# A change to a kernel

A Trainium2 kernel in raw Bass. Each change is traced through the code before it is run; then its result is given, and at the end why.

## The inputs

From the reference program:

~~~python
D_MODEL = 1024
BATCH = 1
SEQ = 512
DEPTH = 2
GRID_W = 64
CTX_LEN = 256
N_EVEN = (DEPTH + 1) // 2
N_ODD = DEPTH // 2
FOURIER_GROUPS = 4
FOURIER_DIM = 128
FOURIER_WIDTH = FOURIER_GROUPS * FOURIER_DIM
NA_HEADS = 8
NA_HEAD_DIM = 64
NA_WIDTH = NA_HEADS * NA_HEAD_DIM
NA_KH_MAX = 8
NA_KW = 16
AB_IN = FOURIER_WIDTH + 3 * NA_WIDTH
AB_OUT = FOURIER_WIDTH + NA_WIDTH
DIFF_HEADS = 8
DIFF_HEAD_DIM = 64
DIFF_V_DIM = 2 * DIFF_HEAD_DIM
DIFF_QK_WIDTH = DIFF_HEADS * 2 * DIFF_HEAD_DIM
DIFF_V_WIDTH = DIFF_HEADS * DIFF_V_DIM
ROPE_THETA = 10000.0
Q_BLOCK = 128
MLP_HIDDEN = 4 * D_MODEL
NORM_EPS = 1e-6
SUBLN_EPS = 1e-5
NEG_INF = -1e30
kernel_name = 'hybrid_fourier_natten_diffattn_dit'
_drawn_inputs = setup_inputs
def setup_inputs(seed: int = 0) -> dict:
    key = jax.random.key(seed)
    ks = jax.random.split(key, 22)
    D = D_MODEL
    def nrm(k, shape, scale):
        return jax.random.normal(k, shape, jnp.float32) * scale
    return {
        'x': nrm(ks[0], (BATCH, SEQ, D), 1.0),
        'c': nrm(ks[1], (BATCH, D), 1.0),
        'ctx': nrm(ks[2], (BATCH, CTX_LEN, D), 1.0),
        'c_ctx': nrm(ks[3], (D,), 1.0),
        'w_mod': nrm(ks[4], (DEPTH, D, 6 * D), 0.5 * D ** -0.5),
        'b_mod': nrm(ks[5], (DEPTH, 6 * D), 0.02),
        'norm_mix_g': 1.0 + nrm(ks[6], (DEPTH, D), 0.02),
        'norm_mlp_g': 1.0 + nrm(ks[7], (DEPTH, D), 0.02),
        'w_mlp_in': nrm(ks[8], (DEPTH, D, MLP_HIDDEN), D ** -0.5),
        'w_mlp_out': nrm(ks[9], (DEPTH, MLP_HIDDEN, D), MLP_HIDDEN ** -0.5),
        'w_in_ab': nrm(ks[10], (N_EVEN, D, AB_IN), D ** -0.5),
        'w_out_ab': nrm(ks[11], (N_EVEN, AB_OUT, D), AB_OUT ** -0.5),
        'na_rpb': nrm(ks[12], (N_EVEN, NA_HEADS, 2 * NA_KH_MAX - 1, 2 * NA_KW - 1), 0.1),
        'w_qkv_diff': nrm(ks[13], (N_ODD, D, 2 * DIFF_QK_WIDTH + DIFF_V_WIDTH), D ** -0.5),
        'w_out_diff': nrm(ks[14], (N_ODD, DIFF_V_WIDTH, D), DIFF_V_WIDTH ** -0.5),
        'diff_lq1': nrm(ks[15], (N_ODD, DIFF_HEAD_DIM), 0.1),
        'diff_lk1': nrm(ks[16], (N_ODD, DIFF_HEAD_DIM), 0.1),
        'diff_lq2': nrm(ks[17], (N_ODD, DIFF_HEAD_DIM), 0.1),
        'diff_lk2': nrm(ks[18], (N_ODD, DIFF_HEAD_DIM), 0.1),
        'diff_subln_g': 1.0 + nrm(ks[19], (N_ODD, DIFF_V_DIM), 0.02),
        'final_norm_g': 1.0 + nrm(ks[20], (D,), 0.02),
    }
def setup_inputs(seed=0):
    import zlib
    import numpy as np
    out = dict(_drawn_inputs(seed))
    spreads = {}
    factors = {'norm_mix_g': 8.0,
     'norm_mlp_g': 4.524,
     'na_rpb': 8.0,
     'diff_lq1': 6.785,
     'diff_lk1': 8.0,
     'diff_lq2': 7.208,
     'diff_lk2': 200.0,
     'diff_subln_g': 200.0,
     'final_norm_g': 25.963}
    for name, (base, spread) in spreads.items():
        noise = np.random.default_rng([zlib.crc32(name.encode()), seed]).standard_normal(out[name].shape)
        drawn = base * np.exp(spread * noise) if base else spread * noise
        out[name] = jnp.asarray(drawn.astype(out[name].dtype))
    for name, factor in factors.items():
        out[name] = (out[name] * factor).astype(out[name].dtype)
    return out
~~~

## The kernel

This version passes the check below. Parts that the changes do not touch are left out, as marked.

~~~python
from contextlib import ExitStack, contextmanager
import numpy as np
import concourse.bass as bass
from concourse import mybir
F32 = mybir.dt.float32
F32R = mybir.dt.float32r
ALU = mybir.AluOpType
ACT = mybir.ActivationFunctionType
AX = mybir.AxisListType
P = 128
D = 1024
KT = D // P
LAT, CTX = 512, 256
TOK = LAT + CTX
NT = TOK // P
ROWS, COLS = 8, 64
HEADS, HD = 8, 64
HID_BLOCKS = 4
EPS, SUB_EPS = 1e-6, 1e-5
# ... lines 20 to 27 left out
SLOTS = 4
# ... lines 29 to 31 left out
PE_MODS = 12
RING = 4
# ... lines 34 to 41 left out
class Steps:
    def __init__(self, eng, sem):
        self.eng, self.sem, self.n = eng, sem, 0
    def wait(self, ins):
        ins.then_inc(self.sem, 1)
        self.n = self.n + 1
        self.eng.wait_ge(self.sem, self.n)
# ... lines 49 to 55 left out
def build(nc, t):
    ctx = ExitStack()
    with ctx:
        base = 16512
        def at(name, shape, dt, offset):
            return nc.alloc_sbuf_tensor_at(name, shape, dt, offset=offset)
        size = lambda *shape: int(np.prod(shape)) * 4
        x_at = base
        a_at = x_at + size(TOK, KT)
# ... lines 65 to 68 left out
        rest = con_at + 5632
# ... lines 70 to 79 left out
        def const(name, shape, dt=F32):
            o = c_off[0]
            c_off[0] += (size(*shape[1:]) + 31) // 32 * 32
            assert c_off[0] <= rest
            return at(name, shape, dt, o)
        ident = const("ident", [P, P])
# ... lines 86 to 92 left out
        eps_c = const("eps_c", [P, 2])
        stat = const("stat", [P, 64])
# ... lines 95 to 100 left out
        subg = const("subg", [P, 2])
        ctmp = at("ctmp", [P, KT, 2], F32, mod_at)
        mod_ring = at("mod_ring", [P, RING, 512], F32, mod_at)
        mod_acc = at("mod_acc", [P, 2, 512], F32, mod_at + size(RING, 512))
# ... lines 105 to 141 left out
        j_at = a_at
        o0_hi = at("o0_hi", [P, 4, TOK], F32R, a_at + size(8, TOK))
        o0_lo = at("o0_lo", [P, 4, TOK], F32R, a_at + size(12, TOK))
# ... lines 145 to 152 left out
        q_hi = [at(f"q_hi{i}", [P, TOK], F32R, qk_at[i]) for i in range(HPAIRS)]
        k_hi = [at(f"k_hi{i}", [P, TOK], F32R, qk_at[i] + size(TOK)) for i in range(HPAIRS)]
        last_at = j_at + 3 * size(2, TOK)
        q_lo = [at(f"q_lo{i}", [P, TOK], F32R, x_at + size(i, TOK) if i < 3 else last_at) for i in range(HPAIRS)]
# ... lines 157 to 163 stand in the diff
        v1 = at("v1", [P, NT, D], F32, rest + size(HEADS, LAT + TOK))
        cs_at = rest + size(HEADS, LAT + TOK) + size(NT, D)
        cosb = at("cosb", [P, LAT], F32, cs_at)
        sinb = at("sinb", [P, LAT], F32, cs_at + size(LAT))
        rt = at("rt", [P, 3, LAT], F32, cs_at + size(2, LAT))
        pair_at = [a_at, a_at + size(2, LAT + TOK)]
# ... lines 170 to 173 left out
        turn_at = a_at + size(4, LAT + TOK)
        aturn = [at(f"aturn{p}", [P, NT, 256], F32, turn_at + p * size(NT, 256)) for p in range(2)]
        o_raw = at("o_raw", [P, HEADS, LAT], F32, turn_at + 2 * size(NT, 256))
        assert turn_at + 2 * size(NT, 256) + size(HEADS, LAT) <= raw_at
        aprob = at("aprob", [P, 3, 2, TOK], F32, cs_at)
        l_at = cs_at + size(6, TOK)
        l_first = at("l_first", [P, 4 * HEADS], F32, l_at)
        l_eps = at("l_eps", [P, 4 * HEADS], F32, l_at + size(4 * HEADS))
        assert l_at + size(8 * HEADS) <= 229360
# ... lines 183 to 195 stand in the diff
            return ctx.enter_context(nc.semaphore(name))
        cond_in = sem("cond_in")
        consts_in = sem("consts_in")
# ... lines 199 to 201 left out
        oneh_in = sem("oneh_in")
# ... lines 203 to 209 left out
        mod_done = sem("mod_done")
        exp_c = sem("exp_c")
        cact_ok = sem("cact_ok")
        group_ok = sem("group_ok")
# ... lines 214 to 243 left out
        qk_out = sem("qk_out")
# ... lines 245 to 248 left out
        u_lo_s = sem("u_lo_s")
# ... lines 250 to 280 left out
        kl1 = sem("kl1")
        leps_ok = sem("leps_ok")
# ... lines 283 to 293 left out
        sub_mm = sem("sub_mm")
        sub_sqrt = sem("sub_sqrt")
        sub_rec = sem("sub_rec")
        sub_bc = sem("sub_bc")
        sub_t = sem("sub_t")
        sub_hi = sem("sub_hi")
# ... lines 300 to 317 left out
        def mod_banks(m):
            return (m, 2 + m) if m < 2 else (4, 5)
# ... lines 320 to 341 left out
        both = ((0, 0, LAT), (1, LAT, CTX))
# ... lines 343 to 368 left out
        def _(sp):
# ... lines 370 to 409 left out
            for u in range(FIRST["out0"]):
                load_unit(u + SLOTS, u % SLOTS)
                if u == FIRST["v0"]:
                    sp.wait_ge(unit_done, FIRST["v0"])
                    sp.wait_ge(mod_done, PE_MODS)
# ... lines 415 to 438 left out
            def mlp_loads(layer, b, mod, last=False):
                for i in range(16):
                    u = FIRST[f"mlp{layer}"] + i
                    load_unit(u + SLOTS + 16 * b, u % SLOTS)
                    if mod and i in MOD_AT[last]:
                        j, ks = MOD_AT[last][i]
# ... lines 445 to 450 left out
            sp.wait_ge(mod_done, 24)
            sp.dma_start(cosb[:], t["cos"]).then_inc(table_in, 16)
            sp.dma_start(sinb[:], t["sin"]).then_inc(table_in, 16)
            for u in range(FIRST["k1"], FIRST["out1"]):
# ... lines 455 to 462 stand in the diff
                mlp_loads(1, b, False)
            for i in range(16 - SLOTS):
                u = FIRST["mlp1"] + i
# ... lines 466 to 477 left out
        def _(pool):
# ... lines 479 to 488 left out
            def norm(i, nxt):
                if i:
                    low(nxt + AHEAD, (nxt + AHEAD) % SLOTS, 4)
                tok = part(i, 1)[3]
                for k in range(KT):
# ... lines 494 to 498 left out
                    nc.gpsimd.tensor_tensor(h_lo[:, k, tok], tmp_b[:, k % 2, tok], h_hi[:, k, tok].bitcast(F32),
                                            op=ALU.subtract).then_inc(h_made, 1)
# ... lines 501 to 521 left out
            def bias_low(hp, v):
                for i in range(2):
                    pool.wait_ge(bh_made, 6 * hp + 2 * v + i + 1)
                    nc.gpsimd.tensor_tensor(bias_lo[:, hp % 2, i, v], bias[:, hp % 2, i, v], bias_hi[i][v][:].bitcast(F32),
                                            op=ALU.subtract).then_inc(bl_made, 1)
            def heads_low(hp):
# ... lines 528 to 530 left out
                nc.gpsimd.tensor_tensor(q_lo[hp][:], q0[:, hp], q_hi[hp][:].bitcast(F32), op=ALU.subtract).then_inc(ql_made, 1)
                pool.wait_ge(kh_made, hp + 1)
                nc.gpsimd.tensor_tensor(k_lo[hp][:], k0[:, hp], k_hi[hp][:].bitcast(F32), op=ALU.subtract).then_inc(kl_made, 1)
            def out_low(j):
                hp, sl = j // 3, slice(256 * (j % 3), 256 * (j % 3) + 256)
                pool.wait_ge(oh_made, j + 1)
                nc.gpsimd.tensor_tensor(o0_lo[:, hp, sl], o0_raw[j % 2][:], o0_hi[:, hp, sl].bitcast(F32),
                                        op=ALU.subtract).then_inc(ol_made, 1)
# ... lines 539 to 573 left out
            def keys_low1(h):
# ... lines 575 to 578 left out
                ins.then_inc(kl1, 1)
# ... lines 580 to 617 left out
        def _(act):
# ... lines 619 to 637 left out
            def squares_part(i, m, j):
                x, _, cols, tok = part(i, j)
# ... lines 640 to 653 left out
            def h_high(i, j, k):
                _, v, _, tok = part(i, j)
# ... lines 656 to 687 left out
            def last_tail():
# ... lines 689 to 691 left out
                for m in range(4, KT):
                    squares_part(4, m, 1)
                    if m > 4:
                        nc.scalar.activation(x_gain[:, m - 5], xl[:, m, 256:LAT], ACT.Copy,
                                             scale=gains[:, 4, m:m + 1]).then_inc(gain_made, 1)
                norm_root(4, 1)
                act.wait_ge(norm_rows, 10)
                nc.scalar.activation(rows_last[:], ps[:, 7, 0:256], ACT.Copy).then_inc(rows_copied, 1)
# ... lines 700 to 729 left out
            nc.scalar.activation(ctmp[:], cond[:], ACT.Exp, scale=-1.0).then_inc(exp_c, 1)
            def half_rows(m):
# ... lines 732 to 735 left out
                nc.scalar.activation(mod_acc[:, m % 2], ps[:, bank], ACT.Copy).then_inc(half_out, 1)
# ... lines 737 to 765 left out
            for i in range(4):
# ... lines 767 to 770 left out
                for bank, c0, n in both if i < 3 else even:
                    ins = nc.scalar.activation(f_hi[:, i, c0:c0 + n], ps[:, 2 * f_pair(i) + bank, 0:n], ACT.Copy)
# ... lines 773 to 776 left out
            nc.scalar.activation(dft_hi[:], dft_raw[:], ACT.Copy).then_inc(dft_hi_s, 1)
            for name, dst, scale in (("q0", q0, -1.0 / 8), ("k0", k0, 1.0)):
                for i in range(4):
# ... lines 780 to 782 left out
                    for bank, c0, n in even:
                        ins = nc.scalar.activation(dst[:, i, c0:c0 + n], ps[:, 2 * (u % 2) + bank, 0:n],
                                                   ACT.Copy, scale=scale)
                    ins.then_inc(qk_out, 1)
# ... lines 787 to 792 stand in the diff
                                     ps[:, V_BANK[n % 6]], ACT.Copy).then_inc(u_hi_s, 1)
            for i in range(5):
                high_u(FIRST["dft"] + i + AHEAD)
            for g in range(4):
                act.wait_ge(unit_done, FIRST["dft"] + 4)
                nc.scalar.activation(y_hi[:, g, 0:LAT], ps[:, g], ACT.Copy).then_inc(y_hi_s, 1)
            for g in range(2):
                act.wait_ge(unit_done, FIRST["dft"] + 5)
                nc.scalar.activation(y_hi[:, 2 * g:2 * g + 2, LAT:TOK],
                                     ps[:, 6 + g].rearrange("p (g c) -> p g c", g=2), ACT.Copy).then_inc(y_hi_s, 1)
            for i in range(2):
                high_u(FIRST["v0"] + i + AHEAD)
            def queries_high(hp):
                if hp == 1:
                    act.wait_ge(unit_done, FIRST["out0"])
                nc.scalar.activation(q_hi[hp][:], q0[:, hp], ACT.Copy).then_inc(qh_made, 1)
            def keys_high(hp):
                nc.scalar.activation(k_hi[hp][:], k0[:, hp], ACT.Copy).then_inc(kh_made, 1)
            def bias_high(hp, v):
# ... lines 812 to 814 left out
                for i in range(2):
                    nc.scalar.activation(bias_hi[i][v][:], bias[:, hp % 2, i, v], ACT.Copy).then_inc(bh_made, 1)
            def exps0(g, i):
# ... lines 818 to 821 left out
                nc.scalar.activation(prob0[:, c, 0:w], ps[:, c, 0:w], ACT.Exp, scale=-1.0, bias=stat[:, c:c + 1],
                                     accum_out=stat[:, 4 + c:5 + c]).then_inc(e_made, 1)
            def spread_rows(j):
# ... lines 825 to 827 left out
                nc.scalar.activation(o0_raw[j % 2][:], ps[:, 6 + j % 2, 256:512], ACT.Copy).then_inc(rows_out, 1)
            def out_high(j):
                act.wait_ge(od_made, j + 1)
                nc.scalar.activation(o0_hi[:, j // 3, 256 * (j % 3):256 * (j % 3) + 256], o0_raw[j % 2][:],
                                     ACT.Copy).then_inc(oh_made, 1)
            act.wait_ge(mod_done, PE_MODS)
            nc.scalar.activation(ident_r[:], ident[:], ACT.Copy).then_inc(ident_ok, 1)
# ... lines 835 to 842 left out
            for n in range(NT):
                nc.scalar.activation(v0[:, n], ps[:, V0_BANK[n]], ACT.Copy).then_inc(v0_out, 1)
            for g in range(NTILES + 5):
                hp, t_ = g // NT, g % NT
# ... lines 847 to 870 left out
            for i in range(16):
# ... lines 872 to 874 left out
                if i < 8:
                    act.wait_ge(unit_done, u + 1)
                    nc.scalar.activation(k1[:, i, LAT:TOK], ps[:, 2 * (i % 3) + 1, 0:CTX], ACT.Copy).then_inc(kc_out, 1)
            def keys_high1(h):
                nc.scalar.activation(akh[h % 2][:], k1[:, h], ACT.Copy).then_inc(kh1, 1)
            for j in range(2):
                for i in range(4 - j):
                    high_u(FIRST["v1"] + 4 * j + i + AHEAD)
                if j == 0:
                    act.wait_ge(rope_done, 1)
                    act.wait_ge(unit_done, FIRST["v1"] + 4)
                    for n in range(NT):
                        nc.scalar.activation(v1[:, n, 0:512], ps[:, V1_BANK[0][n]], ACT.Copy).then_inc(v1_out, 1)
# ... lines 888 to 892 left out
            for n in range(0, NT, 2):
                act.wait_ge(v1_full, n + 1)
                nc.scalar.activation(v1[:, n, 512:D], ps[:, V1_BANK[1][n]], ACT.Copy).then_inc(v1_out, 1)
            def turned1(n, j):
                m = n // 2
                act.wait_ge(tr1, 2 * n + j + 1)
                if n % 2 == 0 and j == 0 and m >= 2:
                    act.wait_ge(pv1, m - 1)
                nc.scalar.activation(aturn[m % 2][:, 3 * j:3 * j + 3, P * (n % 2):P * (n % 2) + P],
                                     turn_ps.rearrange("p (c q) -> p c q", c=3), ACT.Copy).then_inc(th1, 1)
            def out_copy(m):
                act.wait_ge(pv1, m + 1)
                nc.scalar.activation(o_raw[:, m // 2, 256 * (m % 2):256 * (m % 2) + 256], out_ps,
                                     ACT.Copy).then_inc(o1, 1)
            def exps(n, i):
                act.wait_ge(m1, 2 * n + 2)
                if n >= 3 and i == 0:
                    act.wait_ge(tr1, 2 * n - 4)
                c = 16 + 2 * (n % 2) + i
                total = stat[:, 22 + n % 3:23 + n % 3] if i else l_first[:, n:n + 1]
# ... lines 913 to 938 stand in the diff
                if i < 4:
                    squares(3, i)
            tail(3, FIRST["mlp1"])
            mlp(1)
        @block.vector
        def _(dve):
            st = Steps(dve, dsteps)
            V = nc.vector
            tt = V.tensor_tensor
            def mod_step(k, target, vs):
                dve.wait_ge(mod_in[k % RING], target)
                w = mod_ring[:, k % RING]
                for v in range(vs):
                    if k == 0:
                        ins = V.tensor_scalar(mod_acc[:, v], w, cact[:, 0, v:v + 1], None, ALU.mult)
                    else:
                        dve.wait_ge(dsteps, st.n + 1 - vs)
# ... lines 956 to 959 left out
                dve.wait_ge(dsteps, st.n)
                dve.sem_inc(mod_used, 1)
                if k == KT - 1:
                    st.wait(V.tensor_copy(acc_hi[:, 0:vs], mod_acc[:, 0:vs]))
                    tt(acc_lo[:, 0:vs], mod_acc[:, 0:vs], acc_hi[:, 0:vs].bitcast(F32), op=ALU.subtract).then_inc(mod_summed, 1)
            def early_steps(m, ks):
                acc = early_acc[m % 2]
                for k in ks:
                    dve.wait_ge(big_in[2][k // 4], mod_slot(m)[1])
                    for v in range(2):
                        if k == 0:
                            ins = V.tensor_scalar(acc[:, v], mod_w[2][:, k], cact[:, 0, v:v + 1], None, ALU.mult)
                        else:
                            dve.wait_ge(dsteps, st.n - 1)
# ... lines 974 to 977 left out
                    if k % 4 == 3:
                        dve.wait_ge(dsteps, st.n)
                        dve.sem_inc(early_used, 1)
            def early_split(m):
                st.wait(V.tensor_copy(acc_hi[:], early_acc[m % 2][:]))
                tt(early_lo[m % 2][:], early_acc[m % 2][:], acc_hi[:].bitcast(F32), op=ALU.subtract).then_inc(mod_summed, 1)
            def extract(b, j, vs, m=None):
# ... lines 985 to 997 left out
                dve.wait_ge(dsteps, st.n)
                st.wait(V.tensor_reduce(modr[:, 0:vs], acc[:, 0:vs], AX.X, ALU.add))
# ... lines 1000 to 1002 left out
                ins.then_inc(mod_done, 1)
            def scales(i, halves=(0, 1)):
                m = 12 * (i // 2) + 2 * (1 + 3 * (i % 2))
                vs = 2 if i < 3 else 1
                for a in halves:
                    dve.wait_ge(mod_done, (2 + 2 * a, PE_MODS, 24, 24)[i])
                    st.wait(V.scalar_tensor_tensor(out=gs[:, i, 0:vs, 4 * a:4 * a + 4], in0=mods[:, m + a, 0:vs, :], scalar=1.0,
                                                   in1=gains[:, i, 4 * a:4 * a + 4].unsqueeze(1).broadcast_to([P, vs, 4]),
                                                   op0=ALU.add, op1=ALU.mult))
            def sum_squares(i, m):
# ... lines 1013 to 1016 left out
                else:
                    dve.wait_ge(sq_summed, WHOLE[i] + m)
                    tt(ssum[:, 0:n], ssum[:, 0:n], tmp_b[:, m % 2, 0:n], op=ALU.add).then_inc(sq_summed, 1)
            def sum_part(i, m, j):
                tok = part(i, j)[3]
# ... lines 1022 to 1025 left out
                tt(ssum[:, tok], ssum[:, tok], tmp_b[:, m % 2, tok], op=ALU.add).then_inc(sqp_summed[j], 1)
            def norm_root(i, j):
                c0, c1 = part(i, j)[3].start // P, part(i, j)[3].stop // P
                dve.wait_ge(norm_sqrt, 2 * i + j + 1)
                st.wait(V.reciprocal(stat[:, 48 + c0:48 + c1], stat[:, 40 + c0:40 + c1]))
# ... lines 1031 to 1033 left out
            def add_part(i, m, j):
# ... lines 1035 to 1042 left out
                V.scalar_tensor_tensor(out=x[:, m, cols], in0=ps[:, 2 * (u % 2) + j, 0:width(cols)],
                                       scalar=gate((i - 1) // 2, 2 if i % 2 else 5, v, m), in1=x[:, m, cols],
                                       op0=ALU.mult, op1=ALU.add).then_inc(x_added if j else first_added, 1)
            def t_part(i, j, k):
                x, v, cols, tok = part(i, j)
# ... lines 1048 to 1051 left out
                V.scalar_tensor_tensor(out=tmp_a[:, k % 2, tok], in0=x[:, k, cols], scalar=gs[:, i, v, k:k + 1],
                                       in1=ps[:, 6 + j, 0:width(cols)], op0=ALU.mult, op1=ALU.mult).then_inc(t_made, 1)
            def h_low(i, k):
                _, v, _, tok = part(i, 0)
# ... lines 1056 to 1058 left out
                V.scalar_tensor_tensor(out=h_lo[:, k, tok], in0=tmp_a[:, k % 2, tok], scalar=gate(i // 2, 3 * (i % 2), v, k),
                                       in1=h_hi[:, k, tok].bitcast(F32), op0=ALU.add, op1=ALU.subtract).then_inc(h_made, 1)
# ... lines 1061 to 1112 left out
            def result(j, k):
                cols = part(4, j)[2]
                V.scalar_tensor_tensor(out=out_t[:, k, cols], in0=xl[:, k, cols], scalar=gains[:, 4, k:k + 1],
                                       in1=ps[:, 6 + j, 0:width(cols)], op0=ALU.mult, op1=ALU.mult).then_inc(out_made, 1)
# ... lines 1117 to 1145 left out
            def hidden(layer, b, i):
# ... lines 1147 to 1154 left out
                st.wait(V.tensor_copy(hid_hi[:, i, 0:n], tmp_b[:, i % 2, 0:n]))
                tt(hid_lo[:, i, 0:n], tmp_b[:, i % 2, 0:n], hid_hi[:, i, 0:n].bitcast(F32),
                   op=ALU.subtract).then_inc(hid_made, 1)
# ... lines 1158 to 1184 left out
            st.wait(V.memset(cact_wide[:], 0.0))
            st.wait(V.memset(mod_acc[:, 0, 0:P], 1.0))
            st.wait(V.tensor_copy(ones_r[:], mod_acc[:, 0, 0:P]))
            V.memset(eps_c[:, 0:1], EPS)
            st.wait(V.memset(eps_c[:, 1:2], SUB_EPS))
            dve.sem_inc(ones_ok, 1)
            dve.wait_ge(exp_c, 1)
            st.wait(V.tensor_scalar(ctmp[:], ctmp[:], 1.0, None, ALU.add))
            st.wait(V.reciprocal(ctmp[:], ctmp[:]))
            st.wait(tt(cact[:], cond[:], ctmp[:], op=ALU.mult))
            V.tensor_copy(cact_wide[:, :, 0:2], cact[:]).then_inc(cact_ok, 1)
            def half_add(m):
                dve.wait_ge(half_turned, half_index(m) + 1)
                c = chunk_of(m)
                tt(mods[:, c], ps[:, mod_banks(m)[1], 0:8].rearrange("p (c v) -> p v c", v=2),
                   b_mod[:, c].unsqueeze(1).broadcast_to([P, 2, 4]), op=ALU.add).then_inc(mod_done, 1)
            dve.wait_ge(x_in, 32)
            tt(ssum[:, 0:LAT], xl[:, 0], xl[:, 0], op=ALU.mult).then_inc(sq_made, 1)
            tt(ssum[:, LAT:TOK], xc[:, 0], xc[:, 0], op=ALU.mult).then_inc(sq_summed, 1)
            sum_squares(0, 1)
            sum_squares(0, 2)
# ... lines 1206 to 1212 stand in the diff
            for m in (6, 7):
                for j in range(2):
                    sum_part(0, m, j)
            half_add(0)
            dve.wait_ge(lam_exp, 1)
            st.wait(V.scalar_tensor_tensor(out=lam_t[:, 4:5], in0=lam_t[:, 3:4], scalar=LAM_INIT,
                                           in1=lam_t[:, 2:3], op0=ALU.subtract, op1=ALU.subtract))
# ... lines 1220 to 1228 left out
            def f_low(i):
                u = FIRST["f"] + i
                dve.wait_ge(f_hi_s, i + 1)
                for bank, c0, n in both if i < 3 else even:
                    ins = tt(f_lo[:, i, c0:c0 + n], ps[:, 2 * f_pair(i) + bank, 0:n],
                             f_hi[:, i, c0:c0 + n].bitcast(F32), op=ALU.subtract)
                ins.then_inc(f_out, 1)
            early_steps(4, range(4))
# ... lines 1237 to 1244 stand in the diff
            dve.wait_ge(dft_lo_s, 1)
            early_steps(5, (2, 3))
            for m in (5, 6, 7):
# ... lines 1248 to 1250 left out
                early_split(m)
# ... lines 1252 to 1255 left out
            for n in range(2 * NT):
                sl = slice(2 * (n % 2), 2 * (n % 2) + 2)
                dve.wait_ge(u_hi_s, n + 1)
                tt(u_lo[:, n // 2, sl].rearrange("p g c -> p (g c)"), ps[:, V_BANK[n % 6]],
                   u_hi[:, n // 2, sl].rearrange("p g c -> p (g c)").bitcast(F32), op=ALU.subtract).then_inc(u_lo_s, 1)
            scales(1)
            for g in range(4):
                dve.wait_ge(y_hi_s, g + 1)
                tt(y_lo[:, g, 0:LAT], ps[:, g], y_hi[:, g, 0:LAT].bitcast(F32), op=ALU.subtract).then_inc(y_lo_s, 1)
            for g in range(2):
                dve.wait_ge(y_hi_s, 5 + g)
                sl = slice(2 * g, 2 * g + 2)
                tt(y_lo[:, sl, LAT:TOK], ps[:, 6 + g].rearrange("p (g c) -> p g c", g=2),
                   y_hi[:, sl, LAT:TOK].bitcast(F32), op=ALU.subtract).then_inc(y_lo_s, 1)
            def least(g, i):
                dve.wait_ge(s_made, 2 * g + i + 1)
                c = 2 * (g % 2) + i
                V.tensor_reduce(stat[:, c:c + 1], ps[:, c, 0:span(g)], AX.X, ALU.min).then_inc(m_made, 1)
            def inverse(g):
# ... lines 1275 to 1278 left out
                V.reciprocal(stat[:, r:r + 2], stat[:, c:c + 2]).then_inc(r_made, 1)
# ... lines 1280 to 1284 left out
            def out_scaled(j):
                dve.wait_ge(rows_out, j + 1)
                tt(o0_raw[j % 2][:], ps[:, 6 + j % 2, 0:256], o0_raw[j % 2][:], op=ALU.mult).then_inc(od_made, 1)
# ... lines 1288 to 1311 left out
            for i in range(16):
# ... lines 1313 to 1317 left out
                st.wait(V.stream_shuffle(rt[:, 0], src, swap))
                V.scalar_tensor_tensor(out=rt[:, 1], in0=src, scalar=f, in1=cosb[:], op0=ALU.mult,
                                       op1=ALU.mult).then_inc(rope_read, 1)
                st.wait(V.scalar_tensor_tensor(out=rt[:, 2], in0=rt[:, 0], scalar=f, in1=sinb[:], op0=ALU.mult, op1=ALU.mult))
# ... lines 1322 to 1327 stand in the diff
                else:
                    dve.wait_ge(unit_done, FIRST["out1"])
                V.tensor_copy(v1[:, n, 512:D], ps[:, V1_BANK[1][n]]).then_inc(v1_dve, 1)
            def least1(n):
                for i in range(2):
                    dve.wait_ge(s1, 2 * n + 2)
                    c = 16 + 2 * (n % 2) + i
                    V.tensor_reduce(stat[:, c:c + 1], scores_ps(n)[:, TOK * i:TOK * i + TOK], AX.X, ALU.min).then_inc(m1, 1)
            def ratio(n):
                dve.wait_ge(e1, 2 * n + 2)
                c, d = 22 + n % 3, 28 + 2 * (n % 3)
                st.wait(V.reciprocal(stat[:, d:d + 1], stat[:, c:c + 1]))
                st.wait(V.tensor_scalar(stat[:, d + 1:d + 2], stat[:, d:d + 1], lam_t[:, 4:5], l_first[:, n:n + 1],
                                        ALU.mult, ALU.mult))
            def combine(n):
                d = 29 + 2 * (n % 3)
                V.scalar_tensor_tensor(out=aprob[:, n % 3, 0], in0=aprob[:, n % 3, 1], scalar=stat[:, d:d + 1],
                                       in1=aprob[:, n % 3, 0], op0=ALU.mult, op1=ALU.add).then_inc(a1, 1)
            def eps_terms(n0, n1):
                V.scalar_tensor_tensor(out=l_eps[:, n0:n1], in0=l_first[:, n0:n1], scalar=SUB_EPS * P,
                                       in1=l_first[:, n0:n1], op0=ALU.mult, op1=ALU.mult).then_inc(leps_ok, 1)
            N1 = 4 * HEADS
            least1(0)
            least1(1)
            for n in range(N1):
                ratio(n)
                combine(n)
                if n + 2 < N1:
                    least1(n + 2)
                if n == N1 - 3:
# ... lines 1358 to 1369 stand in the diff
                        dve.wait_ge(sub_lo, h - 1)
                    tt(sub_x[:, h % 2], o_raw[:, h], ps[:, 4 + h % 2], op=ALU.mult).then_inc(sub_t, 1)
                if h >= 1:
                    dve.wait_ge(sub_hi, h)
                    V.scalar_tensor_tensor(out=o1_lo[:, h - 1], in0=sub_x[:, (h - 1) % 2], scalar=subg[:, 1:2],
                                           in1=o1_hi[:, h - 1].bitcast(F32), op0=ALU.mult,
                                           op1=ALU.subtract).then_inc(sub_lo, 1)
# ... lines 1377 to 1386 left out
        def _(pe):
            mm = nc.tensor.matmul
# ... lines 1389 to 1419 left out
            def mod_mm(b, j):
                pe.wait_ge(mod_done, PE_MODS + 3 * b + j)
# ... lines 1422 to 1426 left out
            def norm_sums(i, j):
                tok = part(i, j)[3]
# ... lines 1429 to 1433 left out
            def norm_spread(i, j):
                tok = part(i, j)[3]
# ... lines 1436 to 1438 left out
            def tail(i, u, hi, lo, after_first=None):
                def half(m, j):
                    s, tok = (u + m) % SLOTS, part(i, j)[3]
# ... lines 1442 to 1465 left out
            def first_three(i, u, pairs):
# ... lines 1467 to 1470 left out
                for p in range(2):
                    tok = part(i, p)[3]
# ... lines 1473 to 1491 left out
            def head_three(p, steps):
                tok = part(0, p)[3]
# ... lines 1494 to 1570 left out
            def early_mm(m):
                pe.wait_ge(mod_summed, m - 3)
                if m > 4:
                    pe.wait_ge(mod_done, MOD_ORDER.index(m - 1) + 1)
                for v in range(2):
                    mm(ps[:, 6 + v], ones_r[:], early_lo[m % 2][:, v], start=True, stop=False)
                    ins = mm(ps[:, 6 + v], ones_r[:], acc_hi[:, v], start=False, stop=True)
                ins.then_inc(mod_rows, 1)
            def half_turn(m):
                pe.wait_ge(half_out, half_index(m) + 1)
                if m == 0:
                    pe.wait_ge(group_ok, 1)
                if m == 3:
                    pe.wait_ge(mod_done, m)
# ... lines 1585 to 1591 stand in the diff
            def hold(n, bank):
                for _ in range(n):
                    mm(ps[:, bank].rearrange("p (c q) -> p c q", c=4), ones_r[:],
                       ones_r[:].unsqueeze(1).broadcast_to([P, 4, P]), start=True, stop=True)
# ... lines 1596 to 1598 left out
            mm(ps[:, 6, 0:2], ones[0:HD, :], lam_t[0:HD, 0:2], start=True, stop=True).then_inc(lam_mm, 1)
# ... lines 1600 to 1620 left out
            pe.wait_ge(mod_done, 4)
# ... lines 1622 to 1624 left out
            for i in range(12):
# ... lines 1626 to 1628 left out
                elif i >= 6:
                    pe.wait_ge(qk_out, i - 5)
# ... lines 1631 to 1641 left out
                if i == 3:
                    pe.wait_ge(f_out, 3)
                    half_mm(8)
                elif i in (5, 7, 9):
# ... lines 1646 to 1655 stand in the diff
                    g = 2 * (n % 2) + j
# ... lines 1657 to 1669 stand in the diff
                                    (w_hi[:, s, 512 * j:512 * j + 512], w_lo[:, s, 512 * j:512 * j + 512]),
                                    i == 0 and j == 0, i == 3 and j == 1)
                ins.then_inc(unit_done, 1)
# ... lines 1673 to 1678 stand in the diff
                    n = 4 + j % 2
                    ins = three(ps[:, 6 + g // 2, 256 * (g % 2):256 * (g % 2) + 256], (u_hi[:, n, g, c], u_lo[:, n, g, c]),
                                (w_hi[:, s, 256 * j:256 * j + 256], w_lo[:, s, 256 * j:256 * j + 256]), j == 0, j == 3)
            ins.then_inc(unit_done, 1)
# ... lines 1683 to 1687 left out
            def scores(g):
                hp, t_ = g // NT, g % NT
                if t_ == 0:
# ... lines 1691 to 1696 left out
                tok = slice(P * t_, P * t_ + P)
# ... lines 1698 to 1721 left out
            def weigh(g):
                hp, t_, b = g // NT, g % NT, 6 + g // 2 % 2
                pe.wait_ge(th_made, 2 * g + 2)
                pe.wait_ge(r_made, g + 1)
                if g == 0:
                    pe.wait_ge(v0_out, NT)
# ... lines 1728 to 1748 left out
            pe.wait_ge(mod_done, PE_MODS)
# ... lines 1750 to 1788 left out
            def scores1(n):
                h, p = n // 4, n // 4 % 2
                if n % 4 == 0:
                    pe.wait_ge(ql1, h + 1)
                    pe.wait_ge(kl1, h + 1)
                if n >= 2:
                    pe.wait_ge(e1, 2 * n - 2)
                elif n == 0:
                    pe.wait_ge(v1_out, NT + 1)
                else:
                    pe.wait_ge(v1_out, NT + 2)
                    pe.wait_ge(v1_dve, 2)
                tok = slice(P * (n % 4), P * (n % 4) + P)
# ... lines 1802 to 1820 left out
            def turn1(n, j):
                if j == 0:
                    pe.wait_ge(a1, n + 1)
                if n or j:
                    pe.wait_ge(th1, 2 * n + j)
                else:
                    pe.wait_ge(v1_out, NT + 3)
                for c in range(3):
                    ins = nc.tensor.transpose(turn_ps[:, P * c:P * c + P],
                                              aprob[:, n % 3, 0, P * (3 * j + c):P * (3 * j + c) + P], ident[:])
                ins.then_inc(tr1, 1)
            def weigh1(m, j):
                h = m // 2
                pe.wait_ge(th1, 4 * m + 3 + j)
                if m >= 1 and j == 0:
                    pe.wait_ge(o1, m)
                for c in range(3 * j, 3 * j + 3):
                    ins = mm(out_ps, v1[:, c, P * h:P * h + P], aturn[m % 2][:, c], start=c == 0, stop=c == NT - 1)
# ... lines 1839 to 1859 stand in the diff
            scores1(1)
            pe.wait_ge(v1_dve, 3)
# ... lines 1862 to 1901 stand in the diff
            for i in range(2, 4):
                u = FIRST["out1"] + i
                pe.wait_ge(x_added, 40 + i - 1)
# ... lines 1905 to 1908 left out
def _order():
    t = np.arange(LAT)
# ... lines 1911 to 1925 left out
def _tables():
# ... lines 1927 to 1933 left out
    freq = np.float32(10000.0) ** (-np.arange(nf, dtype=np.float32) / np.float32(nf))
    ang = np.zeros((P, LAT), np.float32)
    sign = np.zeros((P, 1), np.float32)
    for p in range(P):
        pos = order // COLS if p % 64 < 32 else order % COLS
        ang[p] = pos.astype(np.float32) * freq[p % nf]
        sign[p] = -1.0 if p % 32 < nf else 1.0
    cos = np.cos(ang.astype(np.float64)).astype(np.float32)
    sin = (np.sin(ang.astype(np.float64)) * sign).astype(np.float32)
    mask = np.zeros((P, 3, 32), np.float32)
    for v, qt in ((0, 0), (1, 1), (2, 3)):
        col = 16 * qt + np.arange(P) // ROWS
        start = np.clip(col - 8, 0, COLS - 16)
# ... lines 1947 to 1959 stand in the diff
    out = []
    for v, qt in ((0, 0), (1, 1), (2, 3)):
        qc, qr = 16 * qt + q // ROWS, q % ROWS
        kc, kr = WINDOW[qt] // ROWS + k // ROWS, k % ROWS
        dr = kr[None] - qr[:, None] + 7
        dc = np.clip(kc[None] - qc[:, None], -15, 15) + 15
        out.append(rpb[:, dr, dc])
    return np.stack(out, axis=2)
def _columns(v):
    v = v.reshape(v.shape[:-1] + (v.shape[-1] // P, P))
    return np.moveaxis(v, -1, 0)
# ... lines 1971 to 2004 left out
~~~

## The check

Each version is built for the chip and then run in the instruction-level simulator with its race detector on. The run must end, and the outputs must be finite and agree with the reference within bounds. A version can fail by a data race, a semaphore race, a deadlock, NaN or inf, wrong values, a read of memory that it has not written, or a refusal by the build. The simulator fills memory that was never written with NaN and refuses most reads of bytes that still belong to an earlier tile.

## Change 1, to the kernel above

~~~diff
--- before.py
+++ after.py
@@ -157,7 +157,8 @@
         k_lo = [at(f"k_lo{i}", [P, TOK], F32R, x_at + size(4 + i, TOK) if i < 3 else last_at + size(TOK))
                 for i in range(HPAIRS)]
         assert last_at + size(2, TOK) <= a_at + size(8, TOK)
-        group_sum = const("group_sum", [P, 2])
+        group_sum = const("group_sum", [P, 8])
+        sel = const("sel", [P, 8], F32R)
         mask = const("mask", [P, 3, 32])
         q1 = at("q1", [P, HEADS, LAT], F32, rest)
         k1 = at("k1", [P, HEADS, TOK], F32, rest + size(HEADS, LAT))
@@ -183,13 +184,13 @@
         o1_hi = at("o1_hi", [P, HEADS, LAT], F32R, rest)
         o1_lo = at("o1_lo", [P, HEADS, LAT], F32R, rest + size(HEADS, LAT))
         k1_at = rest + size(HEADS, LAT)
-        sq_at = [rest + size(i + 1, LAT) for i in range(HEADS - 1)] + [k1_at + size(TOK)]
+        sq_at = [rest + size(i + 1, LAT) for i in range(HEADS - 1)] + [k1_at + size(6, TOK)]
         osq = [at(f"osq{i}", [P, LAT], F32, sq_at[i]) for i in range(HEADS)]
-        oneh = at("oneh", [P, HEADS, HEADS], F32, k1_at + size(TOK) + size(LAT))
-        selh = at("selh", [HEADS, HEADS, P], F32, k1_at + size(6, TOK))
-        sub_r = at("sub_r", [P, 2, LAT], F32, x_at + size(KT, LAT))
+        oneh = at("oneh", [P, HEADS - 1, 32], F32, k1_at + size(TOK) + size(LAT))
+        sub_r = at("sub_r", [P, 2, 2, P], F32, x_at + size(KT, LAT))
+        sub_rh = at("sub_rh", [P, 2, P], F32R, x_at + size(KT, LAT) + size(4, P))
+        sub_rl = at("sub_rl", [P, 2, P], F32R, x_at + size(KT, LAT) + size(6, P))
         sub_x = at("sub_x", [P, 2, LAT], F32, x_at + size(KT, LAT) + size(2, LAT))
-        sub_last = at("sub_last", [1, 2, LAT], F32, a_at)
         ps = ctx.enter_context(nc.psum_tensor("ps", [P, 8, 512], F32))
         ones = ones_r[:].bitcast(F32)
         def sem(name):
@@ -455,8 +456,6 @@
                 load_unit(u + SLOTS, u % SLOTS)
             sp.wait_ge(kl1, 2)
             sp.dma_start(oneh[:], t["oneh"]).then_inc(oneh_in, 16)
-            sp.wait_ge(kl1, HEADS)
-            sp.dma_start(selh[:], t["selh"]).then_inc(oneh_in, 16)
             for u in range(FIRST["out1"], FIRST["mlp1"]):
                 load_unit(u + SLOTS, u % SLOTS)
             with sp.Fori(0, HID_BLOCKS - 1) as b:
@@ -787,6 +786,7 @@
                     if u in (5, 7, 9):
                         half_rows((u + 13) // 2)
             act.wait_ge(dft_lo_s, 1)
+            act.wait_ge(mod_done, PE_MODS)
             for n in range(2 * NT):
                 act.wait_ge(u_mm, n + 1)
                 nc.scalar.activation(u_hi[:, n // 2, 2 * (n % 2):2 * (n % 2) + 2].rearrange("p g c -> p (g c)"),
@@ -913,26 +913,37 @@
                 nc.scalar.activation(aprob[:, n % 3, i], scores_ps(n)[:, TOK * i:TOK * i + TOK], ACT.Exp, scale=-1.0,
                                      bias=stat[:, c:c + 1], accum_out=total).then_inc(e1, 1)
             N1 = 4 * HEADS
-            for n in range(N1 + 4):
+            def head_root(g):
+                act.wait_ge(sub_mm, g + 1)
+                nc.scalar.activation(sub_r[:, 0, g], ps[:, g, 0:P], ACT.Sqrt, scale=1.0 / P).then_inc(sub_sqrt, 1)
+            def head_high(h):
+                act.wait_ge(sub_t, h + 1)
+                nc.scalar.activation(o1_hi[:, h], sub_x[:, h % 2], ACT.Copy, scale=subg[:, 1:2]).then_inc(sub_hi, 1)
+            for n in range(N1):
                 for i in range(2):
-                    if 2 <= n <= N1 + 1:
+                    if n >= 2:
                         turned1(n - 2, i)
-                    if n < N1:
-                        exps(n, i)
+                    exps(n, i)
                 if n >= 5 and n % 2 == 1:
                     out_copy((n - 5) // 2)
-                if n == N1 + 1:
-                    act.wait_ge(sub_mm, 1)
-                    nc.scalar.activation(sub_r[0:HEADS - 1, 0], ps[0:HEADS - 1, 0], ACT.Sqrt,
-                                         scale=1.0 / P).then_inc(sub_sqrt, 1)
+            turned1(N1 - 2, 0)
+            nc.scalar.activation(stat[:, 63:64], eps_c[:, 0:1], ACT.Sqrt)
+            turned1(N1 - 2, 1)
+            head_root(0)
+            out_copy(N1 // 2 - 2)
+            turned1(N1 - 1, 0)
+            turned1(N1 - 1, 1)
+            head_high(0)
+            head_high(1)
+            out_copy(N1 // 2 - 1)
             act.wait_ge(sub_sq, HEADS - 1)
             act.wait_ge(o1, HEADS * PAIRS)
             nc.scalar.activation(osq[HEADS - 1][:], o_raw[:, HEADS - 1], ACT.Square).then_inc(sub_sq, 1)
-            act.wait_ge(sub_mm, 2)
-            nc.scalar.activation(sub_last[:, 0], ps[0:1, 1], ACT.Sqrt, scale=1.0 / P).then_inc(sub_sqrt, 1)
-            for h in range(HEADS):
-                act.wait_ge(sub_t, h + 1)
-                nc.scalar.activation(o1_hi[:, h], sub_x[:, h % 2], ACT.Copy, scale=subg[:, 1:2]).then_inc(sub_hi, 1)
+            head_high(2)
+            head_high(3)
+            head_root(1)
+            for h in range(4, HEADS):
+                head_high(h)
             for i in range(5):
                 u = FIRST["out1"] + i
                 high_u(u + AHEAD)
@@ -1206,7 +1217,7 @@
             dve.wait_ge(consts_in, 16 * 6)
             lam = lam_in[:].rearrange("p (a b) -> p a b", b=2)
             tt(lam_t[0:HD, 0:2], lam[:, :, 0], lam[:, :, 1], op=ALU.mult).then_inc(lam_ok, 1)
-            V.tensor_reduce(group_sum[:], ident[:].rearrange("p (g v) -> p v g", g=4)[:, 0:2], AX.X, ALU.add).then_inc(group_ok, 1)
+            V.tensor_reduce(group_sum[:], ident[:].rearrange("p (g v) -> p v g", g=4)[:, 0:8], AX.X, ALU.add).then_inc(group_ok, 1)
             V.tensor_scalar(subg[:, 1:2], subg[:, 0:1], 1.0 - LAM_INIT, None, ALU.mult)
             for m in range(3, 6):
                 sum_squares(0, m)
@@ -1237,8 +1248,8 @@
             for i in range(3):
                 f_low(i)
             early_steps(4, range(4, KT))
+            early_split(4)
             f_low(3)
-            early_split(4)
             early_steps(5, range(2))
             dve.wait_ge(dft_hi_s, 1)
             tt(dft_lo[:], dft_raw[:], dft_hi[:].bitcast(F32), op=ALU.subtract).then_inc(dft_lo_s, 1)
@@ -1322,6 +1333,7 @@
                 dve.wait_ge(rope_read, i + 1)
                 st.wait(tt(dst, rt[:, 1], rt[:, 2], op=ALU.add))
             dve.sem_inc(rope_done, 1)
+            V.tensor_copy(sel[:], group_sum[:])
             for n in range(1, NT, 2):
                 if n < NT - 1:
                     dve.wait_ge(v1_full, n + 1)
@@ -1358,12 +1370,15 @@
                     eps_terms(0, N1 - 4)
                 if n == N1 - 1:
                     eps_terms(N1 - 4, N1)
-            dve.wait_ge(sub_sqrt, 1)
-            V.reciprocal(sub_r[0:HEADS - 1, 1], sub_r[0:HEADS - 1, 0]).then_inc(sub_rec, 1)
+            def head_scales(g):
+                dve.wait_ge(sub_sqrt, g + 1)
+                st.wait(V.reciprocal(sub_r[:, 1, g], sub_r[:, 0, g]))
+                st.wait(V.tensor_copy(sub_rh[:, g], sub_r[:, 1, g]))
+                tt(sub_rl[:, g], sub_r[:, 1, g], sub_rh[:, g].bitcast(F32), op=ALU.subtract).then_inc(sub_rec, 1)
+            head_scales(0)
             for h in range(HEADS + 1):
-                if h == 3:
-                    dve.wait_ge(sub_sqrt, 2)
-                    V.reciprocal(sub_last[:, 1], sub_last[:, 0]).then_inc(sub_rec, 1)
+                if h == 5:
+                    head_scales(1)
                 if h < HEADS:
                     dve.wait_ge(sub_bc, h + 1)
                     if h >= 2:
@@ -1585,7 +1600,7 @@
                 elif m > 8:
                     pe.wait_ge(mod_done, MOD_ORDER.index(m - 1) + 1)
                 for c in range(4):
-                    ins = mm(ps[:, mod_banks(m)[1], 2 * c:2 * c + 2], mod_acc[:, m % 2, P * c:P * c + P], group_sum[:],
+                    ins = mm(ps[:, mod_banks(m)[1], 2 * c:2 * c + 2], mod_acc[:, m % 2, P * c:P * c + P], group_sum[:, 0:2],
                              start=True, stop=True)
                 ins.then_inc(half_turned, 1)
             pe.wait_ge(ones_ok, 1)
@@ -1646,10 +1661,12 @@
                     half_mm((i + 13) // 2)
             pe.wait_ge(f_out, 4)
             pe.wait_ge(dft_lo_s, 1)
-            pe.wait_ge(qk_out, 8)
-            pe.wait_ge(mod_done, PE_MODS)
             for n in range(2 * NT):
                 tok = slice(P * (n // 2), P * (n // 2) + P)
+                if n in (0, 2):
+                    pe.wait_ge(qk_out, 8 if n else 7)
+                if n == 4:
+                    pe.wait_ge(mod_done, PE_MODS)
                 if n >= 6:
                     pe.wait_ge(u_lo_s, n - 5)
                 for j in range(2):
@@ -1657,13 +1674,14 @@
                     ins = three(ps[:, V_BANK[n % 6], 256 * j:256 * j + 256], (f_hi[:, g, tok], f_lo[:, g, tok]),
                                 (dft_hi[:], dft_lo[:]), True, True)
                 ins.then_inc(u_mm, 1)
-            pe.wait_ge(u_lo_s, 2 * NT)
             for i in range(4):
                 u = FIRST["dft"] + i
                 s = u % SLOTS
                 pe.wait_ge(lo_made, u + 1)
                 for g in range(4):
                     c = slice(P * (i // 2), P * (i // 2) + P)
+                    if i == 0:
+                        pe.wait_ge(u_lo_s, 7 + g)
                     for j in range(2):
                         n = 2 * (i % 2) + j
                         ins = three(ps[:, g], (u_hi[:, n, g, c], u_lo[:, n, g, c]),
@@ -1673,6 +1691,7 @@
             u = FIRST["dft"] + 4
             s = u % SLOTS
             pe.wait_ge(lo_made, u + 1)
+            pe.wait_ge(u_lo_s, 2 * NT)
             for g in range(4):
                 for j in range(4):
                     c = slice(P * (j // 2), P * (j // 2) + P)
@@ -1839,21 +1858,21 @@
                 if j:
                     ins.then_inc(pv1, 1)
             def sub_sums(h):
-                last = h == HEADS - 1
+                g = h // (HEADS - 1)
                 pe.wait_ge(sub_sq, h + 1)
-                if last:
-                    mm(ps[0:1, 1], ones[:, 0:1], osq[h][:], start=True, stop=False)
-                else:
-                    mm(ps[0:HEADS - 1, 0], oneh[:, h, 0:HEADS - 1], osq[h][:], start=h == 0, stop=False)
+                for q in range(4):
+                    w = ones[:, 0:32] if g else oneh[:, h]
+                    mm(ps[32 * q:32 * q + 32, g, 0:P], w, osq[h][:, P * q:P * q + P], start=h in (0, HEADS - 1), stop=False)
                 if h >= HEADS - 2:
-                    pe.wait_ge(leps_ok, 2 if last else 1)
+                    pe.wait_ge(leps_ok, g + 1)
                     le = l_eps[:].rearrange("p (h t) -> p t h", t=4)
-                    for t_ in range(4):
-                        tok = slice(P * t_, P * t_ + P)
-                        if last:
-                            ins = mm(ps[0:1, 1, tok], le[:, t_, h:], ident[:], start=False, stop=t_ == 3)
+                    for q in range(4):
+                        if g:
+                            ins = mm(ps[32 * q:32 * q + 32, 1, 0:P], le[:, q, h:].broadcast_to([P, 32]), ident[:],
+                                     start=False, stop=True)
                         else:
-                            ins = mm(ps[0:HEADS - 1, 0, tok], le[:, t_, 0:HEADS - 1], ident[:], start=False, stop=t_ == 3)
+                            ins = mm(ps[32 * q:32 * q + HEADS - 1, 0, 0:P], le[:, q, 0:HEADS - 1], ident[:],
+                                     start=False, stop=True)
                     ins.then_inc(sub_mm, 1)
             N1 = 4 * HEADS
             scores1(0)
@@ -1862,40 +1881,46 @@
             for _ in range(HOLD):
                 mm(ps[:, 7].rearrange("p (c q) -> p c q", c=4), ones_r[:],
                    ones_r[:].unsqueeze(1).broadcast_to([P, 4, P]), start=True, stop=True)
-            for n in range(N1 + 1):
+            for n in range(N1):
                 if n + 2 < N1:
                     scores1(n + 2)
+                if n == N1 - 1:
+                    pe.wait_ge(oneh_in, 16)
+                    for h in range(4):
+                        sub_sums(h)
                 if n >= 1:
                     turn1(n - 1, 1)
+                if n == N1 - 1:
+                    for h in range(4, HEADS - 1):
+                        sub_sums(h)
                 if n >= 3:
                     weigh1((n - 3) // 2, (n - 3) % 2)
-                if n == N1 - 1:
-                    pe.wait_ge(oneh_in, 32)
-                    for h in range(4):
-                        sub_sums(h)
-                if n == N1:
-                    for h in range(4, HEADS - 1):
-                        sub_sums(h)
-                if n < N1:
+                if n < N1 - 1:
                     turn1(n, 0)
-            weigh1(N1 // 2 - 1, 0)
-            weigh1(N1 // 2 - 1, 1)
-            sub_sums(HEADS - 1)
-            pe.wait_ge(sub_rec, 1)
+            weigh1(N1 // 2 - 2, 1)
+            turn1(N1 - 1, 0)
             def spread_head(h):
                 if h >= 2:
                     pe.wait_ge(sub_t, h - 1)
-                if h < HEADS - 1:
-                    mm(ps[:, 4 + h % 2], selh[0:HEADS - 1, h], sub_r[0:HEADS - 1, 1], start=True, stop=True).then_inc(sub_bc, 1)
-                else:
-                    pe.wait_ge(sub_rec, 2)
-                    mm(ps[:, 4 + h % 2], ones[0:1, :], sub_last[:, 1], start=True, stop=True).then_inc(sub_bc, 1)
+                g, c = divmod(h, HEADS - 1)
+                pe.wait_ge(sub_rec, g + 1)
+                for q in range(4):
+                    rows = slice(32 * q, 32 * q + HEADS - 1)
+                    w = sel[rows, c:c + 1].broadcast_to([HEADS - 1, P])
+                    mm(ps[:, 4 + h % 2, P * q:P * q + P], w, sub_rl[rows, g], start=True, stop=False)
+                    ins = mm(ps[:, 4 + h % 2, P * q:P * q + P], w, sub_rh[rows, g], start=False, stop=True)
+                ins.then_inc(sub_bc, 1)
             def head_wait(k):
                 if k + 2 < HEADS:
                     spread_head(k + 2)
+                if k == 1:
+                    sub_sums(HEADS - 1)
                 pe.wait_ge(sub_lo, k + 1)
             spread_head(0)
+            turn1(N1 - 1, 1)
             spread_head(1)
+            weigh1(N1 // 2 - 1, 0)
+            weigh1(N1 // 2 - 1, 1)
             o_t = (lambda k: o1_hi[:, k], lambda k: o1_lo[:, k])
             u = FIRST["out1"]
             unit_pair(u, u % SLOTS, u % 2, *o_t, both[:1], lambda: None, head_wait)
@@ -1947,13 +1972,12 @@
         key = WINDOW[qt] // ROWS + np.arange(32)
         ok = (key[None] >= start[:, None]) & (key[None] < start[:, None] + 16)
         mask[:, v] = np.where(ok, 0.0, -NEG)
-    oneh = np.zeros((P, HEADS, HEADS), np.float32)
-    selh = np.zeros((HEADS, HEADS, P), np.float32)
-    for h in range(HEADS):
+    oneh = np.zeros((P, HEADS - 1, 32), np.float32)
+    oneh[:, 0, HEADS - 1:] = 1.0
+    for h in range(HEADS - 1):
         oneh[:, h, h] = 1.0
-        selh[h, h] = 1.0
     return units, dict(dft128=dft128, cos=cos, sin=sin, mask=mask, ident=np.eye(P, dtype=np.float32),
-                       oneh=oneh, selh=selh)
+                       oneh=oneh)
 def _bias(rpb):
     q = np.arange(P)
     k = np.arange(256)
~~~

### Trace

1. Hunks in diff order:
   - `group_sum` becomes [P,8]; new F32R const `sel` [P,8].
   - `osq[7]` moves to `k1_at + size(6, TOK)`; `oneh` becomes [P,7,32]; `selh` and `sub_last` go; `sub_r` is reshaped; `sub_rh`, `sub_rl` are new.
   - SP: the `kl1` 8 wait and the `selh` load go.
   - ACT: wait `mod_done` 12 before `u_hi`; the tail is reordered with `head_root`, `head_high` and a dummy Sqrt into `stat[:,63]`.
   - DVE: wider reduce; `early_split(4)` before `f_low(3)`; `sel` copy; `head_scales`.
   - PE: `group_sum[:, 0:2]`; DFT waits split; `sub_sums` on four 32-row quadrants of banks 0 and 1; new tail order; `spread_head` with K=7 in banks 4/5.
   - Tables: `oneh` padded.

2. Addresses.
   - From `x_at+16384`: `sub_r` 0..2048, `sub_rh` 2048..3072, `sub_rl` 3072..4096, `sub_x` from 4096. Disjoint.
   - From `k1_at`: `oneh` 5120..6016 lies inside k1 head 1 (3072..6144), and its load waits `kl1` 2.
   - `osq[7]` is 18432..20480, in head 6; `o1_lo` ends at 16384. This matters because `sub_sums(7)` now runs after `o1_lo` writes begin.
   - `o1_lo[2]` (4096..6144) covers `oneh`, but the DVE writes it after `sub_sqrt` 1, hence after `sub_mm` 1, the last reader of `oneh`.
   - `o1_hi[h]` covers `osq[h-1]`, up to `osq[6]`, also after `sub_mm` 1.
   - `sel` adds 32 bytes; `group_sum` was already padded to 32. The const total cannot be formed from the printed lines.

3. Constants. `ident` viewed as (g v), g=4, v=32, summed over g gives `group_sum[p,v]=1` where p%32==v. Columns 0:2 are unchanged. `sel` copies it, so row 32q+c, column c is 1. Its writer is an unsignalled DVE copy. PE reads after `sub_rec`, raised by a later DVE instruction that follows `st.wait`s; the Trainium skill (PSUM page) calls the VectorE queue strict FIFO. Closed.

4. DFT waits. n=0 waits `qk_out` 7, n=2 waits 8, n=4 waits `mod_done` 12. The query/key units use banks 2*(u%2)+j, so the seventh result frees pair 0 and the eighth pair 1. `mod_banks` of late halves is (4,5), `early_mm` uses 6,7. `V_BANK` itself is left out; the y stage's `7 + g` (n=6..9 drained) fits slots 0..3 being banks 0..3. Operands: i=0 needs `u_lo` tiles 0,1 (count 4, has 7); i=1 needs tiles 2,3 (count 8; g=3 of i=0 waited 10); unit 4 needs tiles 4,5 and waits 12. ACT's own `mod_done` 12 keeps `u_hi` writes after the modulation work, whatever memory they share.

5. Does the swap of `early_split(4)` and `f_low(3)` open a race on a bank? `early_mm(4)` waits `mod_summed` 1, which used to imply `f_out` 4; it writes banks 6,7. `f_pair(3)` is left out, as is the call site. Query/key units follow u%2, but the pair of unit 3 is not shown. It remains a residual risk and no fault follows from the printed lines. `acc_hi` has no earlier PE reader through this path, since m=4 is count 1.

6. PE tail, n=31: `oneh_in` 16 is the single DMA's full count. `sub_sums(0..3)` write bank 0; scores 30 were consumed, because `turn1(30,0)` at n=30 waited `a1` 31, which follows `e1` 62. `turn1(30,1)` needs `th1` 61, from ACT's `turned1(30,0)`, which needs `tr1` 61 and `pv1` 14 (`weigh1(13,1)`, n=30). `sub_sums(6)` needs `sub_sq` 7, so `o1` 14: `out_copy(13)` at ACT n=31. `leps_ok` 1 is issued in the DVE loop. No cycle.

7. Next: PE `weigh1(14,0)` needs `th1` 59 and `o1` 14, `weigh1(14,1)` needs 60, `turn1(31,0)` needs `a1` 32 and `th1` 62. ACT: `turned1(30,1)` (`tr1` 62), `head_root(0)` (`sub_mm` 1), `out_copy(14)` (`pv1` 15), `turned1(31,0)` (`tr1` 63). DVE `head_scales(0)` raises `sub_rec` 1. `spread_head(0)` writes bank 4 after `a1` 32, so scores 31 are consumed. `turn1(31,1)` needs `th1` 63; `spread_head(1)` follows; `weigh1(15,0)` needs `th1` 63 and `o1` 15; `weigh1(15,1)` needs 64. ACT's `head_high(0)`, `head_high(1)` need `sub_t` 1, 2, which need `sub_bc` 1, 2. `out_copy(15)` then meets `pv1` 16. Copies m=0..13, 14, 15 are each made once.

8. Can `sub_sums(7)` deadlock inside `head_wait(1)`? It needs `sub_sq` 8, which ACT issues after `out_copy(15)` and before `head_high(2)`. `spread_head(3)` precedes it, so `sub_bc` 4 arrives and ACT passes `head_high(3)` to `head_root(1)`. The DVE at h=4 needs `sub_bc` 5 (`head_wait(2)`) and `sub_hi` 4; at h=5 `head_scales(1)` needs `sub_sqrt` 2, already reachable. `spread_head(7)`, in `head_wait(5)`, needs `sub_rec` 2. Every count is produced earlier.

9. Banks here: `unit_pair` with `both[:1]` uses j=0, banks 0 and 2; head 7's sums use bank 1. Bank 0's sums are copied out before `sub_rec` 1. No overlap.

10. Written bits in `sub_sums`. h=0 starts each quadrant separately, and the PSUM page of the Trainium skill says a start clears bank × written quadrants only, so q=1 spares q=0. Later heads add. All 32 rows are written; rows 7..31 hold head 0's positive sum through `oneh[:,0,7:]=1`, so ACT's 128-row Sqrt and the reciprocal stay finite. The epsilon matmul adds rows 0..6 only, the rows used. The matmul with `stop` writes rows 0..6 only, not rows 7..31; the hardware allows a synchronised read mid-group. Bank 1: head 7 starts and fills all 32 rows.

11. Values: token 128q+t sits at row 32q+c, column t. `le[:, q, h]` through `ident` has that layout. `spread_head` picks row 32q+c for heads 0..6, and c=0, g=1 for head 7; low plus high restores the reciprocal. Each q's start clears bits only, and earlier q groups are complete.

12. Legality: output starts 0/32/64/96, K=7 from the same starts, 128 moving columns; all F32R operands are written under F32R names. Do four row tiles writing bank 4 or 5 collide? The PSUM page warns that writes from different row tiles into one bank × quadrant can raise a collision on silicon. Here they are same-queue matmuls, completing in program order; whether the simulator flags it is not shown. This is the second residual risk.

13. Forecast: no certain fault is found. The riskiest new access is `osq[7]` read late by `sub_sums(7)`, closed by its move past `o1_lo` and by `pe.wait_ge(sub_sq, h + 1)`. The row-tile bank sharing and the swapped `early_split` leave some doubt. A pass is expected.

Verdict before the run: it passes the check (chance of passing: 77 in 100).

### Result

The version failed with a data race.

~~~text
PsumBankConflict: PSUM bank conflict (core 0): PE WRITE(ps) and the earlier PE WRITE(ps) both use PSUM bank 4, partitions 0-31, and nothing orders them: the earlier instruction is PE instruction #6867 and engine PE is only synchronized with PE instructions through #6856. PSUM collision: two Tensor Engine matmuls from different row tiles (stationary operands at SBUF partitions 0 and 32, tiling mode 32x128) write the same PSUM bank quadrant (partitions 0-127 and 0-127) without ordering. The PE array runs different row tiles of one tiling mode concurrently; on trn2 this is NRT error 1004 (PSUM_COLLISION) at 4 or more fp32 columns per matmul and silently wrong sums at 1-2 columns.
Prior Instruction I-13295 :  PE Matmult out=[dt.float32@ps_set+2048:[[4096, 128], [1, 128]]] in=[dt.float32r@sub_rh_167_set:[[256, 7], [1, 128]], dt.float32r@sel_133_set:[[8, 7], [0, 128]]] start_tensor_calc=False stop_tensor_calc=True tile_size=(32, 128) tile_position=(0, 0) 
Current Instruction I-13296 :  PE Matmult out=[dt.float32@ps_set+2176:[[4096, 128], [1, 128]]] in=[dt.float32r@sub_rl_168_set+8192:[[256, 7], [1, 128]], dt.float32r@sel_133_set+256:[[8, 7], [0, 128]]] start_tensor_calc=True stop_tensor_calc=False tile_size=(32, 128) tile_position=(32, 0) 
~~~

## Why change 1 failed

Another version passed the same check. Against the failing version (the hunks that bear on the fault; 4 others are left out):

~~~diff
--- before.py
+++ after.py
@@ -157,8 +157,7 @@
         k_lo = [at(f"k_lo{i}", [P, TOK], F32R, x_at + size(4 + i, TOK) if i < 3 else last_at + size(TOK))
                 for i in range(HPAIRS)]
         assert last_at + size(2, TOK) <= a_at + size(8, TOK)
-        group_sum = const("group_sum", [P, 8])
-        sel = const("sel", [P, 8], F32R)
+        group_sum = const("group_sum", [P, 2])
         mask = const("mask", [P, 3, 32])
         q1 = at("q1", [P, HEADS, LAT], F32, rest)
         k1 = at("k1", [P, HEADS, TOK], F32, rest + size(HEADS, LAT))
@@ -190,6 +189,8 @@
         sub_r = at("sub_r", [P, 2, 2, P], F32, x_at + size(KT, LAT))
         sub_rh = at("sub_rh", [P, 2, P], F32R, x_at + size(KT, LAT) + size(4, P))
         sub_rl = at("sub_rl", [P, 2, P], F32R, x_at + size(KT, LAT) + size(6, P))
+        l_wide = at("l_wide", [P, 4, 32], F32, k1_at + size(6, TOK) + size(LAT))
+        pick = at("pick", [P, P], F32R, k1_at + size(6, TOK) + size(LAT) + size(4, 32))
         sub_x = at("sub_x", [P, 2, LAT], F32, x_at + size(KT, LAT) + size(2, LAT))
         ps = ctx.enter_context(nc.psum_tensor("ps", [P, 8, 512], F32))
         ones = ones_r[:].bitcast(F32)
@@ -1333,7 +1334,6 @@
                 dve.wait_ge(rope_read, i + 1)
                 st.wait(tt(dst, rt[:, 1], rt[:, 2], op=ALU.add))
             dve.sem_inc(rope_done, 1)
-            V.tensor_copy(sel[:], group_sum[:])
             for n in range(1, NT, 2):
                 if n < NT - 1:
                     dve.wait_ge(v1_full, n + 1)
@@ -1367,9 +1368,11 @@
                 if n + 2 < N1:
                     least1(n + 2)
                 if n == N1 - 3:
-                    eps_terms(0, N1 - 4)
+                    st.wait(V.tensor_copy(pick[:], ident[:]))
+                    st.wait(V.memset(l_wide[:, :, HEADS - 1:], 1.0))
+                    eps_terms(l_wide[:, :, 0:HEADS - 1].rearrange("p t h -> p h t"), 0, N1 - 4)
                 if n == N1 - 1:
-                    eps_terms(N1 - 4, N1)
+                    eps_terms(l_eps[:, N1 - 4:N1].unsqueeze(1), N1 - 4, N1)
             def head_scales(g):
                 dve.wait_ge(sub_sqrt, g + 1)
                 st.wait(V.reciprocal(sub_r[:, 1, g], sub_r[:, 0, g]))
@@ -1905,10 +1903,9 @@
                 g, c = divmod(h, HEADS - 1)
                 pe.wait_ge(sub_rec, g + 1)
                 for q in range(4):
-                    rows = slice(32 * q, 32 * q + HEADS - 1)
-                    w = sel[rows, c:c + 1].broadcast_to([HEADS - 1, P])
-                    mm(ps[:, 4 + h % 2, P * q:P * q + P], w, sub_rl[rows, g], start=True, stop=False)
-                    ins = mm(ps[:, 4 + h % 2, P * q:P * q + P], w, sub_rh[rows, g], start=False, stop=True)
+                    w = pick[:, 32 * q + c:32 * q + c + 1].broadcast_to([P, P])
+                    mm(ps[:, 4 + h % 2, P * q:P * q + P], w, sub_rl[:, g], start=True, stop=False)
+                    ins = mm(ps[:, 4 + h % 2, P * q:P * q + P], w, sub_rh[:, g], start=False, stop=True)
                 ins.then_inc(sub_bc, 1)
             def head_wait(k):
                 if k + 2 < HEADS:
~~~

The new `spread_head` slices the contraction to `rows = slice(32 * q, 32 * q + HEADS - 1)`. With K=7 starting at partitions 0, 32, 64 and 96, the four `q` trips fall in four row tiles. All write `ps[:, 4 + h % 2, P * q:P * q + P]`, the same bank on all 128 partitions, with no wait between trips.

The message names the `q` 0 to 1 step. The prior matmul takes `sub_rh` at tile_position (0, 0) and writes from `ps` + 2048 (4 × 512, bank 4). The current one takes `sub_rl` + 8192 (32 × 256) at (32, 0) and writes from + 2176, column 128. PE is synchronised only through #6856.

The deciding rule is in the message and on the Trainium skill's PSUM page: different row tiles of one tiling mode must not write one bank and quadrant together. Disjoint columns do not help.

The repair contracts over all 128 partitions: `pick[:, 32 * q + c:32 * q + c + 1].broadcast_to([P, P])` against `sub_rl[:, g]` and `sub_rh[:, g]`. `pick` is a copy of `ident`, so it selects the row by zeros and a single one. No separate row tiles remain, so this is a cure. All rows must be finite. The padded `oneh` already fills rows 7 to 31 of each quadrant for heads 0 to 6, and `ones[:, 0:32]` fills them for head 7. The matmul that would read `l_wide` is not among the hunks shown.

A chip would be harmed: the page measures error 1004 at four or more columns, and each matmul here writes 128.

The trace in hindsight. Step 12 went wrong. It asked the right question, "Do four row tiles writing bank 4 or 5 collide?", then set it aside with "same-queue matmuls, completing in program order". It assumed that program order of completion keeps two matmuls from overlapping. The PSUM page the step cites says otherwise for different row tiles, and measured it; the TensorE page shows such tiles starting about 4 ns apart. The `rows` slice and the shared `4 + h % 2` bank were printed and settled it without knowledge of the simulator.

Step 13 therefore ranked the wrong access as riskiest: it named `osq[7]`, and reduced a certain fault to "some doubt". The original kernel was safe because `selh[0:HEADS - 1, h]` and `sub_r[0:HEADS - 1, 1]` stay in partitions 0 to 6, with one matmul per head.

Step 5's doubt over `early_split(4)` was not a shown fault. No shown hunk of the repair alters that order, and the repaired version passed the simulator.

To carry over. When a change splits one matmul into several with K of at most 32 whose operands start at partitions 0, 32, 64 and 96, check that unordered ones never write the same PSUM bank and quadrant. Program order on TensorE and disjoint columns do not protect different row tiles of one tiling mode that write one bank and quadrant.
